# A change to a kernel

A Trainium2 kernel in Tile. Each change is traced through the code before it is run; then its result is given, and at the end why.

## The inputs

From the reference program:

~~~python
D_MODEL = 1024
BATCH = 1
SEQ = 2048
DEPTH = 1
N_META = 16
D_MIX = D_MODEL
D_CONV = D_MIX // 2
CONV_HEADS = 8
CONV_WIDTH = 3
D_RET = D_MIX - D_CONV
RET_HEADS = 4
RET_HEAD_DIM = D_RET // RET_HEADS
CHUNK = 128
ROPE_BASE = 10000.0
EPS = 1e-6
N_PROJ = 8
kernel_name = "hymba_conv_retention_hybrid"
_drawn_inputs = setup_inputs
def setup_inputs(seed: int = 0) -> dict:
    key = jax.random.key(seed)
    ks = jax.random.split(key, 8)
    x = jax.random.normal(ks[0], (BATCH, SEQ, D_MODEL), jnp.float32)
    meta = jax.random.normal(ks[1], (N_META, D_MODEL), jnp.float32)
    norm1_g = 1.0 + 0.02 * jax.random.normal(ks[2], (D_MODEL,), jnp.float32)
    w_in = jax.random.normal(ks[3], (D_MODEL, N_PROJ * D_CONV), jnp.float32) * D_MODEL ** -0.5
    conv_w = jax.random.normal(ks[4], (CONV_WIDTH, D_CONV), jnp.float32) * CONV_WIDTH ** -0.5
    ret_norm_g = 1.0 + 0.02 * jax.random.normal(ks[5], (D_RET,), jnp.float32)
    w_out = jax.random.normal(ks[6], (D_MIX, D_MODEL), jnp.float32) * D_MIX ** -0.5
    final_g = 1.0 + 0.02 * jax.random.normal(ks[7], (D_MODEL,), jnp.float32)
    return {"x": x, "meta": meta, "norm1_g": norm1_g, "w_in": w_in, "conv_w": conv_w,
            "ret_norm_g": ret_norm_g, "w_out": w_out, "final_g": final_g}
def setup_inputs(seed=0):
    import zlib
    import numpy as np
    out = dict(_drawn_inputs(seed))
    spreads = {}
    factors = {'norm1_g': 2.678, 'ret_norm_g': 7.685, 'final_g': 2.863}
    for name, (base, spread) in spreads.items():
        noise = np.random.default_rng([zlib.crc32(name.encode()), seed]).standard_normal(out[name].shape)
        drawn = base * np.exp(spread * noise) if base else spread * noise
        out[name] = __import__('jax').numpy.asarray(drawn.astype(out[name].dtype))
    for name, factor in factors.items():
        out[name] = (out[name] * factor).astype(out[name].dtype)
    return out
~~~

## The kernel

This version passes the check below.

~~~python
from contextlib import ExitStack, nullcontext
import concourse.bass as bass
import concourse.tile as tile
from concourse import mybir
from concourse._compat import with_exitstack
from concourse.masks import make_identity
F32 = mybir.dt.float32
F32R = mybir.dt.float32r
BF16 = mybir.dt.bfloat16
U16 = mybir.dt.uint16
AF = mybir.ActivationFunctionType
ALU = mybir.AluOpType
P = 128
D = 1024
SEQ = 2048
NMETA = 16
KT = D // P
NG = 4
EPS = 1e-6
HB = 512
NR = 2
BLK = SEQ // NR
CH = HB // P
KH = KT // 2
CX, CB, CC, CG, Q, K, V, RG = range(8)
RING, RAW, GEN, COPIES = 3, 8, 16, 4
WARM = 10
HIGH = 400
BRIEF = 2
BLOCK = ((0, 7), (1, 5))
FIRST_W, PLAIN_W, B12 = 2, 3, 4
SUMS = (3, 2, 4, 6)
UNITS = (4, 0, 1, 2, 3, 5, 6, 7), (0, 1, 2, 3, 4, 5, 6, 7)
MAKES_SUMS = (1, 2, 3, 5), (1, 2, 3, 4)
FACTOR_STEPS = {
    5: ((1, 0), (1, 2)),
    6: ((0, 0), (0, 1), (0, 2), (1, 0), (1, 2)),
    7: ((0, 0), (0, 1), (0, 2), (1, 0)),
}
def retention_constants():
    import numpy as np
    half = P // 2
    freqs = (1.0 / (10000.0 ** (np.arange(half) / half))).astype(np.float32)
    pos = np.arange(NMETA + SEQ, dtype=np.float32)
    ang = (freqs[:, None] * pos[None, :]).astype(np.float64)
    cos, sin = np.cos(ang), np.sin(ang)
    rot = np.stack([np.concatenate([cos, cos], 0), np.concatenate([sin, -sin], 0)], 1)
    lg = np.log(np.float32(1.0) - np.float32(2.0) ** (-5.0 - np.arange(NG, dtype=np.float32)))
    lg = lg.astype(np.float32).astype(np.float64)
    i = np.arange(P, dtype=np.float64)
    causal = (i[None, :] >= i[:, None]).astype(np.float64)
    kd = np.stack([np.exp(-(i + 1) * g) for g in lg], 1)
    signed = np.concatenate([-sin[:, :NMETA], sin[:, :NMETA]], 0)
    rot_m = np.stack([np.concatenate([cos[:, :NMETA]] * 2, 0), signed], 0).transpose(2, 0, 1)
    rot_m = rot_m[:, :, None, :] * kd[P - NMETA :, None, :, None]
    row = np.stack([np.exp((P + i + 1) * g) * P**-0.5 for g in lg], 1)
    cols = np.concatenate([kd, EPS / (row * row)], 1)
    chunk_decay = [float(np.exp(P * g)) for g in lg], [float(np.exp(-P * g)) for g in lg]
    return {
        "rot": rot.astype(np.float32),
        "rot_m": rot_m.reshape(NMETA, 2, NG, P).transpose(2, 0, 1, 3).astype(np.float32),
        "causal": causal.astype(np.float32),
        "cols": cols.astype(np.float32),
    }, chunk_decay
@with_exitstack
def hybrid_trunk(ctx: ExitStack, tc: tile.TileContext, t, out: bass.AP, chunk_decay):
    nc = tc.nc
    x = t["x"]
    chunk_decay, past = chunk_decay
    const = ctx.enter_context(tc.tile_pool(name="const", bufs=1))
    small = ctx.enter_context(tc.tile_pool(name="small", bufs=2))
    sb = ctx.enter_context(tc.tile_pool(name="sb", bufs=2))
    ps = ctx.enter_context(tc.tile_pool(name="ps", bufs=4, space=bass.MemoryType.PSUM))
    dram = ctx.enter_context(tc.tile_pool(name="dram", bufs=1, space=bass.MemoryType.DRAM))
    def ps_proj():
        return ps.tile([P, HB], F32, name="pj", tag="pj", bufs=4)
    def ps_misc():
        return ps.tile([P, HB], F32, name="ms", tag="ms", bufs=4)
    def gen(name="g"):
        return sb.tile([P, HB + 16], F32, name=name, tag="g", bufs=GEN)[:, : 2 + HB]
    def brief(name="b"):
        return sb.tile([P, HB + 128], F32, name=name, tag="b", bufs=BRIEF)[:, :HB]
    def split(hi, lo, src, scale=None, eng=nc.vector):
        if scale is None:
            nc.scalar.copy(out=hi, in_=src)
            sub(eng, lo, src, hi.bitcast(F32))
            return
        nc.scalar.mul(hi, src, scale)
        nc.vector.scalar_tensor_tensor(
            out=lo, in0=src, scalar=scale, in1=hi.bitcast(F32), op0=ALU.mult, op1=ALU.subtract
        )
    def add(eng, out, a, b):
        eng.tensor_tensor(out=out, in0=a, in1=b, op=ALU.add)
    def sub(eng, out, a, b):
        eng.tensor_tensor(out=out, in0=a, in1=b, op=ALU.subtract)
    def load_raw(loads):
        tiles = []
        for load in loads:
            a = raw()
            load(a)
            tiles.append(a)
        return tiles
    summed = [None]
    def stationary(blocks):
        a11, a12, a21, a22 = blocks
        s1 = sb.tile([P, HB], F32, name="sa", tag="ra", bufs=RAW)
        def parts(src):
            hi = sb.tile([P, HB], F32R, name="wh", tag="wh", bufs=RING)
            lo = sb.tile([P, HB], F32R, name="wl", tag="wl", bufs=RING)
            split(hi, lo, src)
            return hi, lo
        w = [parts(a11), parts(a12)]
        add(nc.gpsimd, s1, a21, a22)
        sub(nc.gpsimd, a21, a11, a21)
        sub(nc.gpsimd, a11, s1, a11)
        summed[0] = nc.gpsimd.tensor_tensor(out=a12, in0=a12, in1=a11, op=ALU.subtract)
        return w + [parts(a) for a in (a11, s1, a21, a12, a22)]
    def operand(i, kt):
        slot = B12 if i == 7 else i
        hi = sb.tile([P, HB], F32R, name=f"mh{i}{kt}", tag=f"mh{slot}{kt}", bufs=1)
        lo = sb.tile([P, HB], F32R, name=f"ml{i}{kt}", tag=f"ml{slot}{kt}", bufs=1)
        return hi, lo
    def parts(m, i, kt, src, factor=None):
        hi, lo = operand(i, kt)
        split(hi, lo, src, factor)
        m[i].append((hi, lo))
    def moving(load, scale=None, after={}):
        m = [[] for _ in range(8)]
        blocks = []
        for j in range(2):
            for half in range(2):
                for kt in range(KH):
                    k = half * KH + kt
                    blocks.append(load(k, j))
                    parts(m, BLOCK[half][j], kt, blocks[-1], scale(k) if scale else None)
                    after.get((j, k), lambda: None)()
        return m, blocks
    def block_sums(b11, b12, b22, b21, t1, t3, f, g, eng=nc.vector):
        def less(out, a, factor, b):
            if factor is None:
                sub(nc.vector, out, a, b)
            else:
                nc.vector.scalar_tensor_tensor(out=out, in0=a, scalar=factor, in1=b, op0=ALU.mult, op1=ALU.subtract)
        if f is not None:
            nc.scalar.mul(b11, b11, f)
        less(t1, b12, f, b11)
        less(b22, b22, g, t1)
        less(b21, b21, g, b22)
        sub(eng, t3, b22, b11)
    def prepare(load, dst, scale=None):
        for kt in range(KH):
            b11, b12, b22, b21 = (load(h * KH + kt, j) for h, j in ((0, 0), (0, 1), (1, 1), (1, 0)))
            f, g = (scale(kt), scale(KH + kt)) if scale else (None, None)
            block_sums(b11, b12, b22, b21, b12, b11, f, g)
            for n, a in enumerate((b12, b22, b11, b21)):
                nc.sync.dma_start(dst[n, kt], a)
            yield
    loaded = [None]
    def prepared(m, src, ns, held={}):
        for n in ns:
            for kt in range(KH):
                a = held.get((n, kt))
                if a is None:
                    a = gen("t")[:, :HB]
                    loaded[0] = nc.sync.dma_start(a, src[n, kt])
                parts(m, SUMS[n], kt, a)
    def idle():
        pass
    copied, taken, factors_ahead = [None], [None], [iter(())]
    def quad(w, m, take, steps=()):
        steps = iter(steps)
        def product(i, bank, first):
            (wh, wl) = w[i]
            for kt in range(KH):
                ks = slice(kt * P, (kt + 1) * P)
                mh, ml = m[i][kt]
                for n, (a, b) in enumerate(((wl, mh), (wh, ml), (wh, mh))):
                    nc.tensor.matmul(
                        bank, a[:, ks], b, start=first and kt == 0 and n == 0, stop=kt == KH - 1 and n == 2,
                        skip_group_check=not first,
                    )
        def copy(bank):
            c = sb.tile([P, HB], F32, name="tc", tag="tc", bufs=COPIES)
            copied[0] = nc.scalar.copy(out=c, in_=bank)
            return c
        def step():
            with tc.issue_after(copied[0].ins):
                next(steps, lambda: None)()
        xb = ps_proj()
        product(0, xb, True)
        c = copy(xb)
        step()
        yb = ps_proj()
        product(1, yb, True)
        take(0, 0, yb, c)
        product(2, xb, False)
        u2 = copy(xb)
        step()
        zb = ps_proj()
        product(3, zb, True)
        c = copy(zb)
        step()
        product(4, xb, False)
        take(1, 1, xb, c)
        product(5, zb, False)
        take(0, 1, zb, u2)
        product(6, xb, False)
        take(1, 0, xb, None)
    def plain_part(n, load, slot):
        a = sb.tile([P, HB], F32, name="ra", tag="ra", bufs=RAW)
        load(a)
        hi, lo = operand(slot, n)
        split(hi, lo, a)
        return a, (hi, lo)
    def plain_parts(loads, slot=PLAIN_W):
        w = {n: plain_part(n, loads[n], slot)[1] for n in (0, 2, 1, 3)}
        return [w[n] for n in range(4)]
    def quad_plain(w, m, take, middle=None):
        for j in range(2):
            banks = [ps_proj() for _ in range(2)]
            for half in range(2):
                for kt in range(KH):
                    ks = slice(kt * P, (kt + 1) * P)
                    mh, ml = m[BLOCK[half][j]][kt]
                    for i in range(2):
                        wh, wl = w[2 * i + half]
                        for n, (a, b) in enumerate(((wh, mh), (wl, mh), (wh, ml))):
                            nc.tensor.matmul(
                                banks[i], a[:, ks], b, start=half + kt + n == 0,
                                stop=half == 1 and kt == KH - 1 and n == 2,
                            )
            for i in range(2):
                take(i, j, banks[i], None)
            if middle and j == 0:
                middle()
    def rsqrt_mean(r, total):
        n, w = total.shape
        v = small.tile([P, CH], F32, name="rs_v", tag="rs_v", bufs=4)
        nc.vector.tensor_scalar(
            out=v[:n, :w], in0=total, scalar1=1.0 / D, scalar2=EPS, op0=ALU.mult, op1=ALU.add
        )
        nc.gpsimd.tensor_tensor(out=r, in0=v[:n, :w], in1=neg_half[:n, :w], op=ALU.pow)
        return v[:n, :w]
    def diagonal(out, col, n):
        a = col.shape[1]
        nc.vector.tensor_tensor(
            out=out,
            in0=ident[:n, :n].rearrange("p (a c) -> p a c", a=1).broadcast_to([n, a, n]),
            in1=col.rearrange("p (a c) -> p a c", c=1).broadcast_to([n, a, n]),
            op=ALU.mult,
        )
    def spread(col, n, dst, squares=None, two_part=False):
        a = col.shape[1]
        diag = sb.tile([P, HB], F32R if two_part else F32, name="rot", tag="rot", bufs=1)
        diag = diag.rearrange("p (a c) -> p a c", a=CH)[:n, :a, :n]
        rp = ps_misc()
        rows = rp[:, : a * n].rearrange("p (a c) -> p a c", a=a)
        if two_part:
            high, low = (small.tile([P, CH], t, name="ch", tag=f"ch{t}")[:n, :a] for t in (F32R, F32))
            nc.vector.tensor_copy(out=high, in_=col)
            sub(nc.vector, low, col, high.bitcast(F32))
            highs = gen("dg")[:, :HB].bitcast(F32R).rearrange("p (a c) -> p a c", a=CH)[:n, :a, :n]
            for c in range(a):
                nc.scalar.mul(highs[:, c], ident[:n, :n], high[:, c : c + 1].bitcast(F32))
            diagonal(diag, low, n)
            nc.tensor.matmul(rows, ones_r[:n].broadcast_to([n, P]), highs, start=True, stop=False)
            nc.tensor.matmul(rows, ones_r[:n].broadcast_to([n, P]), diag, start=False, stop=True)
        else:
            diagonal(diag, col, n)
            nc.tensor.matmul(rows, ones[:n].broadcast_to([n, P]), diag, start=True, stop=True)
        nc.scalar.copy(out=dst, in_=rp[:, : a * n])
        if squares is not None:
            nc.scalar.activation(squares, rp[:, : a * n], AF.Square)
    gain = const.tile([P, KT], F32, name="gain")
    ident = const.tile([P, P], F32, name="ident")
    ones = const.tile([P, 1], F32, name="ones")
    ones_r = const.tile([P, 1], F32R, name="ones_r")
    neg_half = const.tile([P, CH], F32, name="neg_half")
    meta_s = const.tile([P, KT, NMETA], F32, name="meta_s")
    cols = const.tile([P, 2 * NG], F32, name="cols")
    conv_w = const.tile([P, NG, 3], F32, name="conv_w")
    ret_g = const.tile([P, NG], F32, name="ret_g")
    causal = const.tile([P, P], F32, name="causal")
    conv_carry = [const.tile([P, 2], F32, name=f"carry{g}") for g in range(NG)]
    state = [const.tile([P, P], F32, name=f"state{h}") for h in range(NG)]
    kd_col, eps_col = (cols[:, NG * i : NG * (i + 1)] for i in range(2))
    def raw():
        return sb.tile([P, HB], F32, name="ra", tag="ra", bufs=RAW)
    def load_rows(r, n):
        row = r * BLK + n * P
        tiles = [gen("n")[:, :HB] if r else raw() for _ in range(2)]
        for half, a in enumerate(tiles):
            nc.sync.dma_start(a, x[row : row + P, half * HB : (half + 1) * HB])
        return tiles
    def spread_factors(ss, rr, rr2, two_part):
        add(nc.vector, ss[:, 0, :], ss[:, 0, :], ss[:, 1, :])
        rc = small.tile([P, CH], F32, name="rc", tag="rc")
        v = rsqrt_mean(rc, ss[:, 0, :])
        spread(rc, P, rr, rr2, two_part)
        rc2 = small.tile([P, CH], F32, name="rc2", tag="rc2")
        nc.vector.tensor_tensor(out=rc2, in0=rc, in1=rc, op=ALU.mult)
        vk = small.tile([P, NG, CH], F32, name="vk", tag="vk", bufs=2 * NR)
        nc.vector.tensor_tensor(
            out=vk,
            in0=kd_col.rearrange("p (h c) -> p h c", c=1).broadcast_to([P, NG, CH]),
            in1=rc2.rearrange("p (h c) -> p h c", h=1).broadcast_to([P, NG, CH]),
            op=ALU.mult,
        )
        ev = small.tile([P, NG, CH], F32, name="ev", tag="ev", bufs=2 * NR)
        nc.vector.tensor_tensor(
            out=ev,
            in0=eps_col.rearrange("p (h c) -> p h c", c=1).broadcast_to([P, NG, CH]),
            in1=v.rearrange("p (h c) -> p h c", h=1).broadcast_to([P, NG, CH]),
            op=ALU.mult,
        )
        return vk, ev
    def row_tile(name, pair):
        return sb.tile([P, BLK], F32, name=name, tag=f"rr{pair}", bufs=2)
    def row_factors(r, f):
        f.extend([row_tile("rr", r), row_tile("rr2", r), []])
        rows = load_rows(r, 0)
        yield
        for j in range(2):
            ss = small.tile([P, 2, CH], F32, name="ss", tag="ss")
            for c in range(CH):
                for half, a in enumerate(rows):
                    nc.scalar.activation(a, a, AF.Square, accum_out=ss[:, half, c : c + 1])
                if j * CH + c + 1 < 2 * CH:
                    rows = load_rows(r, j * CH + c + 1)
                yield
            f[2].append(spread_factors(ss, *(a[:, j * HB : (j + 1) * HB] for a in f[:2]), r > 0))
            yield
    def gain_of(k):
        return gain[:, k : k + 1]
    def load_x(r):
        def load(k, j):
            a = gen("x")[:, :HB]
            nc.sync.dma_start(a, t["xT"][r, j, k])
            return a
        return load
    def load_w_out(k, j):
        a = gen("w")[:, :HB]
        nc.sync.dma_start(a, t["w_out"][k, j])
        return a
    sums_x, sums_w = (dram.tile([4, KH, P, HB], F32, name=n, tag=n) for n in ("sums_x", "sums_w"))
    def normalise_meta():
        raw, sq = (a.rearrange("p (k c) -> p k c", k=KT) for a in state[:2])
        nc.sync.dma_start(raw, t["metaT"])
        nc.vector.tensor_tensor(out=sq, in0=raw, in1=raw, op=ALU.mult)
        bank = ps_misc()
        ss = bank[:NMETA, 0:1]
        for kt in range(KT):
            nc.tensor.matmul(ss, sq[:, kt, :], ones, start=kt == 0, stop=kt == KT - 1)
        rc = small.tile([P, CH], F32, name="rc", tag="rc")
        rsqrt_mean(rc[:NMETA, 0:1], ss)
        rr = small.tile([P, NMETA], F32, name="rm", tag="rm", bufs=1)
        spread(rc[:NMETA, 0:1], NMETA, rr)
        rows = rr.rearrange("p (a c) -> p a c", a=1).broadcast_to([P, KT, NMETA])
        gains = gain.rearrange("p (k c) -> p k c", c=1).broadcast_to([P, KT, NMETA])
        nc.vector.tensor_tensor(out=raw, in0=raw, in1=rows, op=ALU.mult)
        nc.vector.tensor_tensor(out=meta_s, in0=raw, in1=gains, op=ALU.mult)
    def meta_products(blocks, early=False):
        bank = ps_misc()
        four = [bank[i * 32 : i * 32 + NMETA, :P] for i in range(4)]
        with tc.high_priority(offset=HIGH) if early else nullcontext():
            for kt in range(KH):
                for i in (3, 2, 1, 0):
                    nc.tensor.matmul(
                        four[i], meta_s[:, i % 2 * KH + kt, :], blocks[i][:, kt * P : (kt + 1) * P],
                        start=kt == 0, stop=kt == KH - 1,
                    )
        scratch = sb.tile([P, HB], F32, name="mk", tag="tc", bufs=COPIES).rearrange("p (a c) -> p a c", a=CH)
        for i in range(4):
            nc.scalar.copy(out=scratch[:NMETA, i], in_=four[i])
        return scratch
    def meta_sums(scratch):
        a, b, c, d = (scratch[:NMETA, i] for i in range(4))
        add(nc.vector, a, a, b)
        add(nc.vector, c, c, d)
        return a, c, b, d
    def meta_table(h):
        rot = sb.tile([P, 2, P], F32, name="mr", tag="mr", bufs=1)[:NMETA]
        nc.sync.dma_start(rot, t["rot_m"][h])
        return rot
    def meta_state(h, scratch, rot):
        k, v, a, b = meta_sums(scratch)
        half = P // 2
        lo, hi = slice(0, half), slice(half, P)
        for i, j in ((lo, hi), (hi, lo)):
            nc.vector.tensor_tensor(out=b[:, i], in0=k[:, j], in1=rot[:, 1, i], op=ALU.mult)
        nc.vector.tensor_tensor(out=a, in0=k, in1=rot[:, 0], op=ALU.mult)
        add(nc.vector, k, a, b)
        up = ps_misc()
        nc.tensor.matmul(up[:, :P], k, v, start=True, stop=True)
        nc.scalar.copy(out=state[h], in_=up[:, :P])
    def meta_carry(g, scratch):
        cc, cx, u, _ = meta_sums(scratch)
        nc.vector.tensor_tensor(out=u, in0=cc, in1=cx, op=ALU.mult)
        tp = ps_misc()
        nc.tensor.transpose(tp[:, :NMETA], u, ident[:NMETA, :NMETA])
        nc.vector.tensor_copy(out=conv_carry[g], in_=tp[:, NMETA - 2 : NMETA])
    def w_loads(n):
        return [lambda a, i=i: nc.sync.dma_start(a, t["w_in"][n, i]) for i in range(4)]
    mixed = [
        dram.tile([2, 2, 2, P, KH, P], F32, name=f"mixed{b}", tag=f"mixed{b}") for b in range(SEQ // HB)
    ]
    def store_mixed(r, j, kt, m):
        d = mixed[2 * r + j]
        nc.sync.dma_start(
            d[:, :, kt // KH, :, kt % KH, :].rearrange("a i p c -> p a i c"),
            m.rearrange("p (a i c) -> p a i c", a=2, i=2),
        )
    def carry(u, g, r):
        nc.gpsimd.tensor_copy(out=u[0][:, 0:2], in_=conv_carry[g])
        nc.gpsimd.tensor_copy(out=u[1][:, 0:2], in_=u[0][:, HB : HB + 2])
        if r < NR - 1:
            nc.gpsimd.tensor_copy(out=conv_carry[g], in_=u[1][:, HB : HB + 2])
    def taps(u, g):
        c = gen("c")[:, :HB]
        nc.scalar.mul(c, u[:, 2:], conv_w[:, g, 2:3])
        for tap in (1, 0):
            nc.vector.scalar_tensor_tensor(
                out=c, in0=u[:, tap : tap + HB], scalar=conv_w[:, g, tap : tap + 1], in1=c, op0=ALU.mult, op1=ALU.add
            )
        return c
    def group_plain(g, m, f, meta, first, between, ahead):
        u = [gen("u") for _ in range(2)]
        raws = []
        rr, rr2 = ([a[:, j * HB : (j + 1) * HB] for j in range(2)] for a in f[:2])
        def mul(eng, out, a, b):
            eng.tensor_tensor(out=out, in0=a, in1=b, op=ALU.mult)
        def take(i, j, pp, c):
            s = u[j][:, 2:]
            if i == 0:
                nc.scalar.copy(out=s, in_=pp)
            else:
                mul(nc.vector, s, pp, s)
        quad_plain(first[0], m, take)
        meta_carry(g, meta)
        def take(i, j, pp, c):
            c = gen("cb")[:, :HB]
            nc.scalar.copy(out=c, in_=pp)
            raws.append(c)
        quad_plain(first[1], m, take)
        between()
        blocks = ahead()
        cs = []
        def complete():
            for j in range(2):
                mul(nc.vector, u[j][:, 2:], u[j][:, 2:], rr2[j])
            with tc.issue_after(summed[0].ins):
                carry(u, g, 0)
            for j in range(2):
                gate = raws[2 * j]
                cs.append(taps(u[j], g))
                mul(nc.vector, gate, gate, rr[j])
                nc.scalar.activation(gate, gate, AF.Silu)
        def close():
            with tc.issue_after(turned[0].ins):
                for j in range(2):
                    mul(nc.vector, cs[j], cs[j], rr[j])
            with tc.issue_after(turned[0].ins):
                for j in range(2):
                    for a in raws[2 * j : 2 * j + 2]:
                        mul(nc.vector, cs[j], cs[j], a)
                    store_mixed(0, j, g, cs[j])
        return blocks, ((idle, idle, complete), idle, close)
    kept = []
    def conv_group(g, r, m, f, blocks, ahead, steps=(), last=False):
        def go_on():
            next(factors_ahead[0], None)
        def behind(quad, *own):
            return [lambda n=n: (own[n](), go_on() if (quad, n) in steps else None) for n in range(3)]
        u = [gen("u") for _ in range(2)]
        rr, rr2 = ([a[:, j * HB : (j + 1) * HB] for j in range(2)] for a in f[:2])
        held = [None]
        def mul(eng, out, a, b):
            eng.tensor_tensor(out=out, in0=a, in1=b, op=ALU.mult)
        def take(i, j, pp, c):
            s = u[j][:, 2:]
            if c is None:
                mul(nc.vector, s, pp, s)
            elif i == 1:
                add(nc.vector, c, pp, c)
                held[0] = c
            else:
                add(nc.vector, s, pp, c)
                mul(nc.vector, s, s, rr2[j])
                if j == 1:
                    mul(nc.gpsimd, s, s, held[0])
        blocks, meta = blocks
        quad(stationary(blocks), m, take, behind(0, idle, idle, idle))
        catch_up(0)
        if meta:
            meta_carry(g, meta)
        carry(u, g, r)
        cs = [taps(u[j], g) for j in range(2)]
        gates = []
        def gated():
            j, c = gates.pop()
            nc.scalar.activation(c, c, AF.Silu)
            mul(nc.gpsimd, cs[j], cs[j], rr[j])
            mul(nc.gpsimd, cs[j], cs[j], c)
        def take(i, j, pp, c):
            if i == 0:
                add(nc.vector, c, pp, c)
                mul(nc.vector, c, c, rr[j])
                gates.append((j, c))
                if j == 1:
                    gated()
                return
            if c is not None:
                add(nc.vector, c, pp, c)
                pp = c
            taken[0] = nc.vector.tensor_tensor(out=cs[j], in0=pp, in1=cs[j], op=ALU.mult)
        n = 2 * (NG + g) + 1
        quad(stationary(load_raw(w_loads(n))), m, take, behind(1, idle, gated, idle))
        catch_up(1)
        blocks = ahead()
        def store():
            for j in range(2):
                store_mixed(r, j, g, cs[j])
        if last:
            kept.append(store)
        else:
            store()
        return blocks
    turned = [None]
    def rotary(a, table):
        h = P // 2
        w = a.shape[1]
        rot = sb.tile([P, HB], F32, name="rot", tag="rot", bufs=1)
        nc.vector.tensor_tensor(out=rot[:h, :w], in0=a[h:], in1=table[h:, 1, :], op=ALU.mult)
        nc.vector.tensor_tensor(out=rot[h:, :w], in0=a[:h], in1=table[:h, 1, :], op=ALU.mult)
        nc.vector.tensor_tensor(out=a, in0=a, in1=table[:, 0, :], op=ALU.mult)
        turned[0] = nc.vector.tensor_tensor(out=a, in0=a, in1=rot[:, :w], op=ALU.add)
    def halves(a):
        return a.bitcast(U16).rearrange("p (n two) -> p two n", two=2)
    def planes(a):
        return a.bitcast(U16).rearrange("p (two n) -> p two n", two=2)
    def cross(across, apart):
        nc.sync.dma_start(
            across.bitcast(U16).rearrange("p (c f) -> p c f", c=2 * CH), apart.bitcast(U16), transpose=True
        )
    def part(a, to_cross=None):
        apart, across = gen("pl")[:, :HB], gen("tr")[:, :HB]
        nc.scalar.copy(out=planes(apart), in_=halves(a))
        if to_cross is None:
            cross(across, apart)
        else:
            to_cross.append((across, apart))
        return across
    waiting = [[], []]
    def catch_up(stage):
        if waiting[stage]:
            with tc.issue_after(copied[0].ins):
                while waiting[stage]:
                    waiting[stage].pop(0)()
    def head(h, r, m, rot_t, f, turning, blocks, ahead, sums, first=(), between=((), idle, idle)):
        to_cross, queried = [], []
        k, v, late = [None, None], [None, None], []
        rot = meta_table(h) if blocks[1] else None
        tables = [rot_t[:, :, j * HB : (j + 1) * HB] for j in range(2)]
        def take(i, j, pp, c):
            if i == 1 and c is None:
                v[j] = part(pp, to_cross if len(first) else None)
                return
            d = gen("kv")[:, :HB]
            if c is None:
                nc.scalar.copy(out=d, in_=pp)
            else:
                add(nc.vector, d, pp, c)
            if i == 0:
                rotary(d, tables[j])
                k[j] = d
            else:
                v[j] = d
                late.append(j)
        if len(first) > 0:
            quad_plain(first[0], m, take)
        else:
            quad(stationary(blocks[0]), m, take, between[0])
            catch_up(0)
        between[1]()
        if to_cross:
            with tc.issue_after(loaded[0].ins):
                for pair in to_cross:
                    cross(*pair)
        q, sg = [None, None], [None, None]
        def take(i, j, pp, c):
            d = gen("qg")[:, :HB]
            if i == 0:
                if c is None:
                    nc.scalar.copy(out=d, in_=pp)
                else:
                    add(nc.vector, d, pp, c)
                rotary(d, tables[j])
                queried.append(turned[0])
                q[j] = d
            else:
                if c is not None:
                    add(nc.vector, d, pp, c)
                    pp = d
                nc.vector.tensor_tensor(out=d, in0=pp, in1=f[0][:, j * HB : (j + 1) * HB], op=ALU.mult)
                sg[j] = d
        across_k, kt = [None, None], [None, None]
        def split_keys(j):
            across_k[j] = part(k[j])
        def join_keys(j):
            kt[j] = brief("kd")
            nc.scalar.copy(out=halves(kt[j]), in_=planes(across_k[j]))
        def split_late():
            for j in late:
                v[j] = part(v[j])
            split_keys(0)
        def join(j):
            a = gen("v")[:, :HB]
            nc.scalar.copy(out=halves(a), in_=planes(v[j]))
            for c in range(CH):
                cs = slice(c * P, (c + 1) * P)
                nc.scalar.mul(a[:, cs], a[:, cs], f[2][j][0][:, h, c : c + 1])
            v[j] = a
        def middle():
            join(0)
            split_keys(1)
        quad(stationary(load_raw(w_loads(2 * h + 1))), m, take, (split_late, middle, lambda: join_keys(0)))
        catch_up(1)
        with tc.issue_after(copied[0].ins):
            join(1)
            join_keys(1)
        between[2]()
        with tc.issue_after(queried[0].ins):
            next(sums, None)
        if blocks[1]:
            with tc.issue_after(queried[0].ins):
                meta_state(h, blocks[1], rot)
        with tc.issue_after(loaded[0].ins) if len(first) else nullcontext():
            blocks = ahead()
        states = [state[h]]
        vt = []
        for j in range(2):
            kd, vj = kt[j], v[j]
            vt.append(vj)
            last = r == NR - 1 and j == 1
            up = ps_misc()
            for c in range(CH - last):
                cs = slice(c * P, (c + 1) * P)
                nc.tensor.matmul(up[:, cs], kd[:, cs], vj[:, cs], start=True, stop=True)
            for c in range(CH - last):
                nxt = sb.tile([P, P], F32, name="state", tag="state", bufs=2 * CH)
                nc.vector.scalar_tensor_tensor(
                    out=nxt, in0=states[-1], scalar=chunk_decay[h], in1=up[:, c * P : (c + 1) * P],
                    op0=ALU.mult, op1=ALU.add,
                )
                states.append(nxt)
        for j in range(2):
            sc = ps_misc()
            for c in range(CH):
                cs = slice(c * P, (c + 1) * P)
                nc.tensor.matmul(sc[:, cs], k[j][:, cs], q[j][:, cs], start=True, stop=True)
            pm = brief("pm")
            nc.vector.scalar_tensor_tensor(
                out=pm.rearrange("p (c i) -> p c i", c=CH), in0=sc.rearrange("p (c i) -> p c i", c=CH),
                scalar=past[h],
                in1=causal.rearrange("p (c i) -> p c i", c=1).broadcast_to([P, CH, P]), op0=ALU.mult, op1=ALU.mult,
            )
            o = ps_misc()
            for c in range(CH):
                cs = slice(c * P, (c + 1) * P)
                nc.tensor.matmul(o[:, cs], pm[:, cs], vt[j][:, cs], start=True, stop=False)
                nc.tensor.matmul(o[:, cs], q[j][:, cs], states[j * CH + c], start=False, stop=True)
            st = small.tile([P, CH, 6], F32, name="st", tag="st")
            mv = small.tile([P, CH, 2], F32, name="mv", tag="mv")
            for c in range(CH):
                nc.vector.bn_stats(out=st[:, c, :], in_=o[:, c * P : (c + 1) * P])
            for c in range(CH):
                nc.vector.bn_aggr(out=mv[:, c, :], in_=st[:, c, :])
            rs = small.tile([P, CH, 1], F32, name="rs", tag="rs")
            ev = f[2][j][1]
            add(nc.vector, rs, mv[:, :, 1:2], ev[:, h, :].rearrange("p (c a) -> p c a", a=1))
            rp = small.tile([P, CH, 1], F32, name="rp", tag="rp")
            nc.gpsimd.tensor_tensor(out=rp, in0=rs, in1=neg_half.rearrange("p (c a) -> p c a", a=1), op=ALU.pow)
            y = pm
            for c in range(CH):
                cs = slice(c * P, (c + 1) * P)
                nc.vector.tensor_scalar(
                    out=y[:, cs], in0=o[:, cs], scalar1=mv[:, c, 0:1], scalar2=rp[:, c, :],
                    op0=ALU.subtract, op1=ALU.mult,
                )
            def turn(j=j, y=y, apart=turning[0][:, j * HB : (j + 1) * HB], across=turning[1][:, j * HB : (j + 1) * HB]):
                nc.scalar.copy(out=planes(apart), in_=halves(y))
                cross(across, apart)
                nc.scalar.activation(sg[j], sg[j], AF.Silu)
                def finish():
                    nc.scalar.copy(out=halves(apart), in_=planes(across))
                    nc.vector.scalar_tensor_tensor(
                        out=sg[j], in0=apart, scalar=ret_g[:, h : h + 1], in1=sg[j], op0=ALU.mult, op1=ALU.mult
                    )
                    store_mixed(r, j, KH + h, sg[j])
                waiting[1].append(finish)
            waiting[0].append(turn)
        if r < NR - 1:
            nc.gpsimd.tensor_copy(out=state[h], in_=states[-1])
        return blocks
    def output(pair, m, final_g):
        d = mixed[pair // 2]
        loads = [
            lambda a, i=i, k=k: nc.sync.dma_start(a.rearrange("p (k c) -> p k c", k=KH), d[pair % 2, i, k])
            for i in range(2)
            for k in range(2)
        ]
        ys = [[None, None], [None, None]]
        ss = small.tile([P, 2, 3], F32, name="so", tag="so")
        cuts = [1, 1]
        for i in range(2):
            for j in range(2):
                y = gen("yo")[:, :HB]
                row = (2 * pair + i) * P
                nc.sync.dma_start(y, x[row : row + P, j * HB : (j + 1) * HB])
                ys[i][j] = y
        last = [None]
        def take(i, j, pp, c):
            y = ys[i][j]
            if c is not None:
                add(nc.vector if pair == 1 else nc.gpsimd, y, y, c)
            junk = sb.tile([P, HB], F32, name="rot", tag="rot", bufs=1)
            cut = 2 if c is None and pair == SEQ // (2 * P) - 1 else 1
            for n in range(cut):
                cs = slice(n * HB // cut, (n + 1) * HB // cut)
                last[0] = nc.vector.tensor_tensor(out=y[:, cs], in0=pp[:, cs], in1=y[:, cs], op=ALU.add)
                at = ss[:, i, 2 * n : 2 * n + 1] if i != j and n else ss[:, i, j : j + 1]
                nc.scalar.activation(junk[:, cs], y[:, cs], AF.Square, accum_out=at)
            cuts[i] = cut
            if i == j:
                ys[i][j] = gen("z")[:, :HB]
                nc.gpsimd.tensor_tensor(out=ys[i][j], in0=y, in1=final_g[:, j * HB : (j + 1) * HB], op=ALU.mult)
        if pair == 0:
            w = plain_parts(loads)
            prepared(m, sums_w, (1, 3))
            quad_plain(w, m, take)
            prepared(m, sums_w, (0, 2), held)
        else:
            quad(stationary(load_raw(loads)), m, take)
        for i in range(2):
            tot = small.tile([P, 1], F32, name="tot", tag="tot")
            add(nc.vector, tot, ss[:, i, 0:1], ss[:, i, 1:2])
            if cuts[i] > 1:
                add(nc.vector, tot, tot, ss[:, i, 2:3])
            rs = small.tile([P, 1], F32, name="rf", tag="rf")
            rsqrt_mean(rs, tot)
            row = (2 * pair + i) * P
            for j in range(2):
                cs = slice(j * HB, (j + 1) * HB)
                y = ys[i][j]
                if i == j:
                    nc.scalar.mul(y, y, rs)
                else:
                    with tc.issue_after(last[0].ins):
                        nc.vector.scalar_tensor_tensor(
                            out=y, in0=y, scalar=rs, in1=final_g[:, cs], op0=ALU.mult, op1=ALU.mult
                        )
                (nc.scalar if i == j and cuts[i] > 1 else nc.sync).dma_start(out[row : row + P, cs], y)
    nc.scalar.dma_start(gain, t["norm1_g"])
    PIECES = slice(0, P), slice(P, HB)
    opening = {n: raw() for n in (0, 2)}
    for n, a in opening.items():
        nc.scalar.dma_start(a[:, PIECES[0]], t["w_in"][2 * NG, n][:, PIECES[0]])
    make_identity(nc, ident)
    nc.gpsimd.memset(ones, 1.0)
    nc.gpsimd.memset(neg_half, -0.5)
    nc.vector.tensor_copy(out=ones_r, in_=ones)
    warm = const.tile([P, P], BF16, name="warm")
    nc.vector.memset(warm, 0.0)
    function = const.tile([P, 1], BF16, name="function")
    nc.scalar.activation(function, warm[:, 0:1], AF.Silu)
    def warm_up(n):
        wp = ps_misc()
        for _ in range(n):
            nc.tensor.matmul(
                wp.rearrange("p (a c) -> p a c", a=CH), warm,
                warm.rearrange("p (a c) -> p a c", a=1).broadcast_to([P, CH, P]), start=True, stop=True,
            )
    def ahead(r, n, early=False):
        if n is None:
            return None
        blocks = load_raw(w_loads(2 * n))
        return blocks, meta_products(blocks, early) if r == 0 else None
    warm_up(WARM)
    factors = [[] for _ in range(NR)]
    held = {}
    for r in range(NR):
        f = factors[r]
        rot_t = sb.tile([P, 2, BLK], F32, name="rot_t", tag="rot_t", bufs=1)
        p0 = NMETA + r * BLK
        def load_tables():
            nc.sync.dma_start(rot_t, t["rot"][:, :, p0 : p0 + BLK])
        if r == 0:
            w = [None] * 4
            loads = w_loads(2 * NG)
            def begin(half):
                if half:
                    for n in (1, 3):
                        w[n] = plain_part(n, loads[n], FIRST_W)
                    return
                for n, a in opening.items():
                    w[n] = a, operand(FIRST_W, n)
                    nc.sync.dma_start(a[:, PIECES[1]], t["w_in"][2 * NG, n][:, PIECES[1]])
                done = []
                for cs in PIECES:
                    with ExitStack() as behind:
                        for ins in done:
                            behind.enter_context(tc.issue_after(ins.ins))
                        for n, a in opening.items():
                            hi, lo = w[n][1]
                            done = [
                                nc.scalar.copy(out=hi[:, cs], in_=a[:, cs]),
                                nc.vector.tensor_tensor(
                                    out=lo[:, cs], in0=a[:, cs], in1=hi[:, cs].bitcast(F32), op=ALU.subtract
                                ),
                            ]
            m, b = moving(
                load_x(r), gain_of, {(0, 0): lambda: begin(0), (0, KH - 1): lambda: begin(1), (0, KT - 1): normalise_meta}
            )
            first = [[p for a, p in w]]
            blocks = None, meta_products([a for a, p in w])
            first.append(plain_parts(w_loads(2 * NG + 1)))
            load_tables()
            nc.sync.dma_start(cols, t["cols"])
            t3 = [a[:, i * HB : (i + 1) * HB] for a in (row_tile("t3", 1) for _ in range(2)) for i in range(2)]
            t1 = [brief("t1") if n < BRIEF else sb.tile([P, HB], F32, name="t1", tag="tc", bufs=COPIES) for n in range(KH)]
            for kt in range(KH):
                b11, b21, b12, b22 = (b[n * KH + kt] for n in range(4))
                block_sums(b11, b12, b22, b21, t1[kt], t3[kt], gain_of(kt), gain_of(KH + kt), nc.gpsimd)
                parts(m, 2, kt, b22)
                parts(m, 6, kt, b21)
            for _ in row_factors(0, f):
                pass
            nc.sync.dma_start(causal, t["causal"])
            nc.sync.dma_start(conv_w, t["conv_w"])
            nc.sync.dma_start(ret_g, t["ret_norm_g"])
            def late_parts():
                for i, held in ((3, t1), (4, t3)):
                    for kt in range(KH):
                        parts(m, i, kt, held[kt])
            between = (), idle, idle
            later = prepare(load_x(1), sums_x, gain_of)
        else:
            m, b = moving(load_x(r), gain_of)
            first = [plain_parts(w_loads(0))]
            load_tables()
            prepared(m, sums_x, (1, 3))
            def rest_of_sums():
                prepared(m, sums_x, (0, 2))
                with tc.issue_after(loaded[0].ins):
                    kept.pop()()
            between = (), rest_of_sums, idle
            blocks = None, None
            later = prepare(load_w_out, sums_w)
        factors_ahead[0] = row_factors(r + 1, factors[r + 1]) if r < NR - 1 else iter(())
        units = UNITS[r]
        turning = None
        special = (first, between)
        for n, unit in enumerate(units):
            following = units[n + 1] if n + 1 < len(units) else None
            rest = lambda: ahead(r, following, early=n == 0)
            if r + n == 0:
                blocks, completion = group_plain(unit - NG, m, f, blocks[1], first, late_parts, rest)
                special = (), completion
            elif unit < NG:
                if turning is None:
                    turning = [row_tile(name, 1 - r) for name in ("apart", "across")]
                sums = later if unit in MAKES_SUMS[r] else iter(())
                blocks = head(unit, r, m, rot_t, f, turning, blocks, rest, sums, *(special if unit == 0 else ()))
            else:
                if r == NR - 1 and following is None:
                    lent = sb.tile([P, 2, BLK], F32, name="held", tag="rot_t", bufs=1)
                    areas = [lent[:, 0], lent[:, 1], row_tile("held", 0), row_tile("held", 0)]
                    for i, a in enumerate(areas):
                        for j in range(2):
                            n, kt = 2 * (i // 2), i % 2 * 2 + j
                            held[n, kt] = a[:, j * HB : (j + 1) * HB]
                            nc.sync.dma_start(held[n, kt], sums_w[n, kt])
                blocks = conv_group(unit - NG, r, m, f, blocks, rest, FACTOR_STEPS.get(unit, ()) if r == 0 else (), r == 0 and following is None)
                if unit in MAKES_SUMS[r]:
                    with tc.issue_after(taken[0].ins):
                        next(later, None)
    m, b = moving(load_w_out)
    final_g = row_tile("final_g", 1)
    nc.sync.dma_start(final_g, t["final_g"].partition_broadcast(P))
    for pair in range(SEQ // (2 * P)):
        output(pair, m, final_g)
def kernel(x, meta, norm1_g, w_in, conv_w, ret_norm_g, w_out, final_g):
    import numpy as np
    import concourse.bacc as bacc
    from concourse.bass_utils import run_bass_kernel_spmd
    tables, chunk_decay = retention_constants()
    x = np.asarray(x).reshape(SEQ, D)
    meta, w_in, w_out = np.asarray(meta), np.asarray(w_in), np.asarray(w_out)
    x_t = x.reshape(NR, 2, HB, KT, P).transpose(0, 1, 3, 4, 2)
    pairs = [(K, V), (Q, RG)], [(CC, CX), (CG, CB)]
    tiles = [[s * NG + g for s in pair] for kind in pairs for g in range(NG) for pair in kind]
    w_tiles = w_in.reshape(2, KH, P, 8 * NG, P).transpose(3, 0, 2, 1, 4).reshape(8 * NG, 2, P, HB)
    w_quads = np.stack([w_tiles[pair] for pair in tiles]).reshape(len(tiles), 4, P, HB)
    arrays = {
        "x": x,
        "xT": x_t,
        "metaT": meta.reshape(NMETA, KT, P).transpose(2, 1, 0),
        "norm1_g": np.asarray(norm1_g).reshape(KT, P).transpose(1, 0),
        "w_in": w_quads,
        "conv_w": np.asarray(conv_w).reshape(3, NG, P).transpose(2, 1, 0),
        "ret_norm_g": np.asarray(ret_norm_g).reshape(NG, P).transpose(1, 0),
        "w_out": w_out.reshape(KT, P, 2, HB).transpose(0, 2, 1, 3),
        "final_g": np.asarray(final_g),
        **tables,
    }
    nc = bacc.Bacc("TRN2", target_bir_lowering=False, num_devices=1, dynamic_dma_scratch_size=1024)
    ins, aps = {}, {}
    for name, a in arrays.items():
        a = np.ascontiguousarray(a)
        ins[f"in_{name}"] = a
        aps[name] = nc.dram_tensor(f"in_{name}", a.shape, mybir.dt.from_np(a.dtype), kind="ExternalInput").ap()
    out = nc.dram_tensor("out_y", (SEQ, D), F32, kind="ExternalOutput").ap()
    with tile.TileContext(nc, schedule_with_timeline_sim=True) as tc:
        hybrid_trunk(tc, aps, out, chunk_decay)
    r = run_bass_kernel_spmd(nc, [ins], core_ids=[0])
    return r.results[0]["out_y"].reshape(1, SEQ, D)
~~~

## The check

Each version is built for the chip and then run in the instruction-level simulator with its race detector on. The run must end, and the outputs must be finite and agree with the reference within bounds. A version can fail by a data race, a semaphore race, a deadlock, NaN or inf, wrong values, a read of memory that it has not written, or a refusal by the build. The simulator fills memory that was never written with NaN and refuses most reads of bytes that still belong to an earlier tile. Tile gives a tile its slot at its first write; tiles of one tag take their slots in the order in which the code first writes them, while other ready work may be reordered; a deadlock over slots is found when the kernel is built. The race detector takes semaphore waits and drains, with what follows from them, as order. Queue order serves between TensorE's matmuls and transposes, except in the row-tile case below; on another engine it does not order a compute instruction's write after an earlier compute instruction's read, whatever the distance. It also counts as data races, when nothing orders them, two engines on one PSUM bank and 32-partition quadrant, reads included; two matmuls from different row tiles of one tiling mode into one bank and quadrant; and two Pool instructions in which different Q7 cores both read or both write the same 16 partitions, the cores being counted from each operand's start partition. A wait on an engine's compute instruction covers its earlier compute instructions. Most reads of SBUF or PSUM bytes last written under another tensor's name are refused, padding included.

## Change 1, to the kernel above

~~~diff
--- before.py
+++ after.py
@@ -85,7 +85,7 @@
             nc.scalar.copy(out=hi, in_=src)
             sub(eng, lo, src, hi.bitcast(F32))
             return
-        nc.scalar.mul(hi, src, scale)
+        scaled[0] = nc.scalar.mul(hi, src, scale)
         nc.vector.scalar_tensor_tensor(
             out=lo, in0=src, scalar=scale, in1=hi.bitcast(F32), op0=ALU.mult, op1=ALU.subtract
         )
@@ -100,7 +100,7 @@
             load(a)
             tiles.append(a)
         return tiles
-    summed = [None]
+    summed, scaled = [None], [None]
     def stationary(blocks):
         a11, a12, a21, a22 = blocks
         s1 = sb.tile([P, HB], F32, name="sa", tag="ra", bufs=RAW)
@@ -124,7 +124,7 @@
         hi, lo = operand(i, kt)
         split(hi, lo, src, factor)
         m[i].append((hi, lo))
-    def moving(load, scale=None, after={}):
+    def moving(load, scale=None, after={}, behind={}):
         m = [[] for _ in range(8)]
         blocks = []
         for j in range(2):
@@ -132,7 +132,8 @@
                 for kt in range(KH):
                     k = half * KH + kt
                     blocks.append(load(k, j))
-                    parts(m, BLOCK[half][j], kt, blocks[-1], scale(k) if scale else None)
+                    with tc.issue_after(behind[j, k]().ins) if (j, k) in behind else nullcontext():
+                        parts(m, BLOCK[half][j], kt, blocks[-1], scale(k) if scale else None)
                     after.get((j, k), lambda: None)()
         return m, blocks
     def block_sums(b11, b12, b22, b21, t1, t3, f, g, eng=nc.vector):
@@ -763,8 +764,7 @@
     nc.scalar.dma_start(gain, t["norm1_g"])
     PIECES = slice(0, P), slice(P, HB)
     opening = {n: raw() for n in (0, 2)}
-    for n, a in opening.items():
-        nc.scalar.dma_start(a[:, PIECES[0]], t["w_in"][2 * NG, n][:, PIECES[0]])
+    nc.scalar.dma_start(opening[0][:, PIECES[0]], t["w_in"][2 * NG, 0][:, PIECES[0]])
     make_identity(nc, ident)
     nc.gpsimd.memset(ones, 1.0)
     nc.gpsimd.memset(neg_half, -0.5)
@@ -797,30 +797,31 @@
         if r == 0:
             w = [None] * 4
             loads = w_loads(2 * NG)
-            def begin(half):
-                if half:
-                    for n in (1, 3):
-                        w[n] = plain_part(n, loads[n], FIRST_W)
-                    return
+            def rest_of_tiles():
+                for n in (1, 3):
+                    w[n] = plain_part(n, loads[n], FIRST_W)
+            def piece(at):
+                cs = PIECES[at]
                 for n, a in opening.items():
-                    w[n] = a, operand(FIRST_W, n)
-                    nc.sync.dma_start(a[:, PIECES[1]], t["w_in"][2 * NG, n][:, PIECES[1]])
-                done = []
-                for cs in PIECES:
-                    with ExitStack() as behind:
-                        for ins in done:
-                            behind.enter_context(tc.issue_after(ins.ins))
-                        for n, a in opening.items():
-                            hi, lo = w[n][1]
-                            done = [
-                                nc.scalar.copy(out=hi[:, cs], in_=a[:, cs]),
-                                nc.vector.tensor_tensor(
-                                    out=lo[:, cs], in0=a[:, cs], in1=hi[:, cs].bitcast(F32), op=ALU.subtract
-                                ),
-                            ]
-            m, b = moving(
-                load_x(r), gain_of, {(0, 0): lambda: begin(0), (0, KH - 1): lambda: begin(1), (0, KT - 1): normalise_meta}
-            )
+                    if n or at:
+                        nc.sync.dma_start(a[:, cs], t["w_in"][2 * NG, n][:, cs])
+                with tc.issue_after(scaled[0].ins):
+                    for n, a in opening.items():
+                        w[n] = a, operand(FIRST_W, n)
+                        hi, lo = w[n][1]
+                        cast = nc.scalar.copy(out=hi[:, cs], in_=a[:, cs])
+                        nc.vector.tensor_tensor(
+                            out=lo[:, cs], in0=a[:, cs], in1=hi[:, cs].bitcast(F32), op=ALU.subtract
+                        )
+                return cast
+            pieces = []
+            after = {
+                (0, 0): lambda: pieces.append(piece(0)),
+                (0, 1): lambda: pieces.append(piece(1)),
+                (0, KH - 1): rest_of_tiles,
+                (0, KT - 1): lambda: (pieces.append(scaled[0]), normalise_meta()),
+            }
+            m, b = moving(load_x(r), gain_of, after, {(0, 1): lambda: pieces[0], (0, 2): lambda: pieces[1]})
             first = [[p for a, p in w]]
             blocks = None, meta_products([a for a, p in w])
             first.append(plain_parts(w_loads(2 * NG + 1)))
@@ -830,7 +831,8 @@
             t1 = [brief("t1") if n < BRIEF else sb.tile([P, HB], F32, name="t1", tag="tc", bufs=COPIES) for n in range(KH)]
             for kt in range(KH):
                 b11, b21, b12, b22 = (b[n * KH + kt] for n in range(4))
-                block_sums(b11, b12, b22, b21, t1[kt], t3[kt], gain_of(kt), gain_of(KH + kt), nc.gpsimd)
+                with tc.issue_after(pieces[2].ins):
+                    block_sums(b11, b12, b22, b21, t1[kt], t3[kt], gain_of(kt), gain_of(KH + kt), nc.gpsimd)
                 parts(m, 2, kt, b22)
                 parts(m, 6, kt, b21)
             for _ in row_factors(0, f):
~~~

### Trace

1. The hunks in order.
- `split`: records the ScalarE `mul` in `scaled[0]`. Data is unchanged.
- `summed, scaled = [None], [None]`: new holder.
- `moving`: new argument `behind`; `parts` for a listed `(j, k)` is traced under `tc.issue_after`. Touches tags `mh*`/`ml*`.
- Prologue: the scalar-queue load of columns 0:128 remains for `opening[0]` only. Tag `ra`, bufs 8.
- `begin` becomes `rest_of_tiles` and `piece(at)`. DMAs move; `operand(FIRST_W, n)` is now called inside `piece`. Tags `mh20`, `ml20`, `mh22`, `ml22`, bufs 1.
- `block_sums` is traced under `tc.issue_after(pieces[2].ins)`.

2. Trace order in `moving` for r = 0, j = 0.
- k=0: load, `parts` with `gain_of(0)`, so `scaled[0]` = mul0. Then `piece(0)`, giving `pieces[0]`.
- k=1: `parts` behind `pieces[0]`, `scaled[0]` = mul1. Then `piece(1)`, giving `pieces[1]`.
- k=2: `parts` behind `pieces[1]`.
- k=3: `rest_of_tiles`.
- k=7: `pieces[2]` = mul7, then `normalise_meta`.

Every list index exists when it is read. `scaled[0]` is set before its first use because `scale` is not None. Each handle comes from an `nc.scalar` call of the kind whose `.ins` `catch_up` already takes from `copied[0]`.

3. Are the raw tiles fully loaded? `if n or at:` selects:
- at=0: n=0 is skipped, having been loaded in the prologue; n=2 loads 0:128.
- at=1: n=0 and n=2 both load 128:512.

Both `opening` tiles receive all 512 columns before `meta_products([a for a, p in w])` reads them. First writes of `ra` run `opening[0]`, `opening[2]`, then n=1 and n=3, which is four of eight slots. The raw side closes.

4. Does the split still fill one pair of tiles per n? The old code:

`w[n] = a, operand(FIRST_W, n)` ran once per n, outside `for cs in PIECES`, and both pieces wrote `w[n][1]`.

The new code has the same line inside `piece`, which runs twice. `operand` calls `sb.tile([P, HB], F32R, name=f"mh{i}{kt}", tag=f"mh{slot}{kt}", bufs=1)` on every call, so each call makes a new tile.
- `piece(0)`, cs = 0:128: tiles A0 (`mh20`/`ml20`) and A2 (`mh22`/`ml22`). Columns 0:128 are written, bytes 0 to 511 of each partition row.
- `piece(1)`, cs = 128:512: new tiles B0 and B2 with the same tags. Columns 128:512 are written, bytes 512 to 2047. `w[n]` is overwritten with B.

No line writes columns 0:128 of B0 or B2.

5. Does the second allocation deadlock first? Each tag has one slot, so B0's first write needs A0 released. The accessors of A0 hi are the cast (write) and the VectorE subtract (read through `hi[:, cs].bitcast(F32)`). A0 lo has only the subtract's write. `w[n]` no longer refers to A, so no matmul reads it. A0 releases once `piece(0)` is done, and that depends on the 0:128 DMAs and on mul0's queue position only. The same holds for A2. B takes the slot with no cycle, so the build has no slot deadlock here.

6. Who reads B? `first = [[p for a, p in w]]` holds B0, the n=1 pair, B2 and the n=3 pair. `group_plain` calls `quad_plain(first[0], m, take)`:
- j=0, half=0, kt=0: `ks = slice(0, 128)`.
- i=0: `wh, wl = w[0]` = B0; the first matmul reads `wh[:, 0:128]`.
- The second matmul reads `wl[:, 0:128]`.
- i=1: `w[2]` = B2, same columns.
- kt=1 to 3 read columns 128:512, which B's own cast and subtract wrote.
- half=1 reads `w[1]` and `w[3]`, fully written by `split` in `plain_part`.

The kt=0 reads take bytes that were never written under B. With bufs=1 B sits in A's slot, and those bytes hold what A's cast and subtract left. The values would be numerically correct, since the address is the same. The check, however, refuses a read of bytes that still belong to an earlier tile. The identical `name` string does not make A and B one tile, because they come from two `sb.tile` calls. This read happens on every schedule, at the first projection matmul of the kernel.

7. Could this appear as a race? The matmul at kt=0 has no writer within B for columns 0:128, so its dependency on A's cast is not direct. It may even lack a dependency on B's first write if tracking goes by region. That would leave the read unordered against A's writes, with the slot still belonging to A. The builder's handling of this case is not in the printed lines. Either way the access is a read of another tile's bytes, and a race report is only a possible second form.

8. Do the `issue_after` edges form a cycle? They link only instructions on the named instruction's engine, here ScalarE. The forced order is mul0, casts of `piece(0)`, mul1, casts of `piece(1)`, mul2. `pieces[0]` is the last cast (n=2), and mul1 follows it. The casts of `piece(1)` follow mul1 and wait for A's release, which needs the subtracts of `piece(0)`. Those read only `a` and A hi, both ahead in the chain. The sync DMAs in `piece` are outside the `with`. Every edge points from a later-traced instruction to an earlier one, so the chain is acyclic.

9. `block_sums` behind mul7. Its one ScalarE instruction is `nc.scalar.mul(b11, b11, f)`. `b11` = `b[kt]`, loaded at k = 0 to 3. mul7 needs load k=7 and slot `mh13`, which is free. The `g` tag holds 16 blocks in 16 slots as before, and load 7 is the eighth of them, so it does not wait on anything `block_sums` frees. The in-place write of `b11` after the reads in `split` is a tile dependency that Tile tracks on that tile. This edge only delays the multiply.

10. Removed ordering. The old `done` edges put the second piece behind the first piece's n=2 cast on ScalarE and n=2 subtract on VectorE. They carried no data dependence, since the column ranges were disjoint. The first load of `opening[2]` moves from the scalar queue to the sync queue, a plain fp32 copy without cast, legal on either. No pool grows: the extra tiles share existing one-slot tags.

11. Weighing. The raw loads, the edges and the space close. The one certain fault is in steps 4 and 6: `operand(FIRST_W, n)` is called per piece, so the tiles kept in `w[0]` and `w[2]` have only columns 128:512 written, and the kt=0 matmuls of `quad_plain` read columns 0:128 left by the earlier tile. A race report on the same bytes is possible but ranks lower, and step 5 found no slot cycle. The forecast is that the simulator refuses this read.

Verdict before the run: it reads memory that it has not written, or goes out of bounds (chance of passing: 7 in 100).

### Result

The version failed with a data race.

~~~text
RaceCondition: Single-core race (core 0)
READ(mh20_143) without proper synchronization with prior op WRITE(mh20_127) which is Activation instruction #5, but this READ is only synchronized with Activation instructions through #4.
Prior Instruction I-129 : ACT TensorCopy wait:S[DMAHW3_49]>=16 out=[dt.float32r@mh20_127_set:[[512, 128], [1, 128]]] in=[dt.float32@ra_94_set:[[512, 128], [1, 128]]]  update:S[Activation_49]++1
Current Instruction I-469 :  PE Matmult wait:S[Activation_49]>=2 out=[dt.float32@pj_467_set:[[512, 128], [1, 512]]] in=[dt.float32r@mh00_122_set:[[512, 128], [1, 512]], dt.float32r@mh20_143_set:[[512, 128], [1, 128]]] start_tensor_calc=True stop_tensor_calc=False tile_size=(128, 128) tile_position=(0, 0) 
~~~

## Trying a fix

Steps 4, 6 and 7 found this fault: `mh20_127` is the tile of `piece(0)`, `mh20_143` the second one that `piece(1)` makes by calling `operand(FIRST_W, n)` again, and I-469 reads columns 0:128 of it with no wait on I-129. The repair has to make each pair once.

~~~diff
--- before.py
+++ after.py
@@ -808,5 +808,6 @@
                 with tc.issue_after(scaled[0].ins):
                     for n, a in opening.items():
-                        w[n] = a, operand(FIRST_W, n)
+                        if at == 0:
+                            w[n] = a, operand(FIRST_W, n)
                         hi, lo = w[n][1]
                         cast = nc.scalar.copy(out=hi[:, cs], in_=a[:, cs])
~~~

With the pair made only at `at == 0`, both pieces write `w[n][1]`, so all 512 columns of `mh20`, `ml20`, `mh22` and `ml22` are written under the tile that the matmuls read, and Tile orders those reads after the writes. No tile is added and the `issue_after` chain stays acyclic. The remaining risk is a second fault in the new order, such as `block_sums` behind `pieces[2]` or a deadlock over slots; steps 8 and 9 make that unlikely. Chance of passing: 90 in 100.

The patched version passed the check.

The run confirms that one pair per `n`, written by both pieces, passes the check; the patched version was not run on a chip. It cures the fault: the matmul's tile now has a writer for columns 0:128. It gives up nothing of the change: the moved loads and the `issue_after` chain stay, though no run tested those hunks alone. `rest_of_tiles` runs once, so it needs no such guard.

## Why change 1 failed

Tile draws a read's dependencies from accesses to the same tile, so a write under the slot's earlier tile orders nothing for it. Before the change, calling `operand` once per `n`, outside `for cs in PIECES`, protected these lines. A chip would be exposed too (not run): the Trainium skill, "Trainium Architecture — The Big Picture", says engines run in parallel and synchronize only through semaphores, so the matmul could load stale weights.

The trace in hindsight. Steps 4 and 6 found the faulty line, tiles and columns. Step 7 found the missing order ("leave the read unordered against A's writes") and then ranked it down: "a race report is only a possible second form". Step 11 kept that rank. Step 8's "forced order" is stronger than its edges: `piece(0)` returns only the cast of n=2, so mul1 is put behind that cast alone, and the cast of n=0 is forced only behind mul0; the same holds for `piece(1)` and mul2. The chain stays acyclic.

The unchecked assumption, in step 6, was that the earlier tile's cast completes before the read, leaving only ownership wrong. The matmul's other operand, the kt=0 block, is written by mul0, ahead of that cast in step 8's own chain, so waiting for it does not cover the cast. Listing the matmul's waits would have shown that only a dependency on the disjoint columns 128:512 could do so, and step 7 had already doubted that one.

Step 6's "The values would be numerically correct" holds only if the cast and the subtract finish first. Whether the ownership refusal would also follow was not shown by a run.

To carry over. When a tile allocation moves into a function called once per piece, check that the tile kept is the one every piece writes. If a read falls on bytes written only under the slot's earlier tile, list the reader's waits: with none covering that write, the first failure can be a data race.
